# A change to a kernel

A Trainium2 kernel in Tile for eight cores. Each change is traced through the code before it is run; then its result is given, and at the end why.

## The inputs

From the reference program:

~~~python
D_MODEL = 1024
BATCH = 1
SEQ = 512
DEPTH = 1
HEAD_DIM = 64
A_HEADS = 8
A_WIDTH = A_HEADS * HEAD_DIM
DECAY_LORA = 64
ICLR_LORA = 64
GATE_LORA = 160
GN_EPS = 64e-5
B_HEADS = 8
B_WIDTH = B_HEADS * HEAD_DIM
MOBA_BLOCK = 256
MOBA_TOP_K = 3
MOBA_Q_CHUNK = 16
FFN_HIDDEN = ((8 * D_MODEL // 3 + 255) // 256) * 256
RMS_EPS = 1e-6
SHIFT_WIDTH = 3 * A_WIDTH + DECAY_LORA + ICLR_LORA + GATE_LORA
PROJ_WIDTH = SHIFT_WIDTH + 3 * B_WIDTH + 2 * D_MODEL
kernel_name = "hybrid_rwkv7_moba_gated_block"
_drawn_inputs = setup_float32
def setup_float32(seed: int = 0) -> dict:
    key = jax.random.key(0)
    ks = jax.random.split(key, 22)
    L = DEPTH
    f32 = jnp.float32
    def nrm(k, shape, scale):
        return jax.random.normal(k, shape, f32) * scale
    return {
        "x": nrm(ks[0], (BATCH, SEQ, D_MODEL), 1.0),
        "norm_mix_g": 1.0 + nrm(ks[1], (L, D_MODEL), 0.02),
        "w_in": nrm(ks[2], (L, D_MODEL, PROJ_WIDTH), D_MODEL ** -0.5),
        "mu_shift": jax.random.uniform(ks[3], (L, SHIFT_WIDTH), f32),
        "w0": jax.random.uniform(ks[4], (L, A_WIDTH), f32, -6.0, 0.0),
        "w_decay_up": nrm(ks[5], (L, DECAY_LORA, A_WIDTH), 0.5 * DECAY_LORA ** -0.5),
        "a0": nrm(ks[6], (L, A_WIDTH), 0.5),
        "w_iclr_up": nrm(ks[7], (L, ICLR_LORA, A_WIDTH), ICLR_LORA ** -0.5),
        "w_gate_up": nrm(ks[8], (L, GATE_LORA, A_WIDTH), GATE_LORA ** -0.5),
        "k_k": 0.85 + nrm(ks[9], (L, A_WIDTH), 0.05),
        "k_a": 1.0 + nrm(ks[10], (L, A_WIDTH), 0.05),
        "r_k": nrm(ks[11], (L, A_HEADS, HEAD_DIM), 0.1),
        "ln_x_w": 1.0 + nrm(ks[12], (L, A_WIDTH), 0.02),
        "ln_x_b": nrm(ks[13], (L, A_WIDTH), 0.02),
        "w_up_a": nrm(ks[14], (L, A_WIDTH, D_MODEL), A_WIDTH ** -0.5),
        "w_up_b": nrm(ks[15], (L, B_WIDTH, D_MODEL), B_WIDTH ** -0.5),
        "w_o": nrm(ks[16], (L, D_MODEL, D_MODEL), D_MODEL ** -0.5),
        "norm_ffn_g": 1.0 + nrm(ks[17], (L, D_MODEL), 0.02),
        "w_ffn_in": nrm(ks[18], (L, D_MODEL, 2 * FFN_HIDDEN), D_MODEL ** -0.5),
        "w_ffn_out": nrm(ks[19], (L, FFN_HIDDEN, D_MODEL), FFN_HIDDEN ** -0.5),
        "norm_final_g": 1.0 + nrm(ks[20], (D_MODEL,), 0.02),
    }
def setup_float32(seed=0):
    import zlib
    import numpy as np
    out = dict(_drawn_inputs(seed))
    spreads = {}
    factors = {'norm_mix_g': 3.801,
     'w_decay_up': 7.212,
     'k_k': 27.079,
     'k_a': 3.041,
     'ln_x_w': 61.998,
     'ln_x_b': 59.278,
     'norm_ffn_g': 11.659,
     'norm_final_g': 8.763}
    for name, (base, spread) in spreads.items():
        noise = np.random.default_rng([zlib.crc32(name.encode()), seed]).standard_normal(out[name].shape)
        drawn = base * np.exp(spread * noise) if base else spread * noise
        out[name] = __import__('jax').numpy.asarray(drawn.astype(out[name].dtype))
    for name, factor in factors.items():
        out[name] = (out[name] * factor).astype(out[name].dtype)
    return out
def setup_inputs():
    return {k: jnp.asarray(v).astype(jnp.bfloat16) for k, v in setup_float32(0).items()}
~~~

## The kernel

This version passes the check below. Parts that the changes do not touch are left out, as marked.

~~~python
import contextlib
import ml_dtypes
import numpy as np
import concourse.bass as bass
from concourse import mybir
BF = mybir.dt.bfloat16
F = mybir.dt.float32
ALU = mybir.AluOpType
ACT = mybir.ActivationFunctionType
KAPPA = 0.5 * float(np.exp(-0.5))
# ... lines 11 to 17 stand in the diff
        spec[n] = (None, None, eight)
    return spec
def _consts():
    p = np.arange(128)
    c = {}
    c["ident"] = np.eye(128)
# ... lines 24 to 34 left out
    c["shift"] = p[None, :] == p[:, None] + 1
    c["carry"] = (p[:, None] == 127) & (p[None, :] == 0)
# ... lines 37 to 45 left out
    cols, off = {}, 0
    for k, v in c.items():
        cols[k] = (off, v.shape[1])
        off += v.shape[1]
    arr = np.concatenate([np.asarray(v, np.float32) for v in c.values()], 1).astype(ml_dtypes.bfloat16)
    return arr, cols
def kernel(tc, ins, outs):
    nc = tc.nc
    out = outs[0]
    pid = nc.sync.partition_id()
    with contextlib.ExitStack() as st:
# ... lines 57 to 59 left out
        def S(shape, dt=BF, name=None, tag=None, bufs=1):
            cnt[0] += 1
            nm = f"{name or 's'}_{cnt[0]}"
            return sb.tile(shape, dt, name=nm, tag=tag or nm, bufs=bufs)
        BUFS = {"pj": 3, "ch": 4, "tp": 1}
        def PM(tag, shape=(128, 512), dt=F):
            cnt[0] += 1
            return pp.tile(list(shape), dt, name=f"{tag}_{cnt[0]}", tag=tag, bufs=BUFS[tag])
        sync, act, dve, pe, pool = nc.sync, nc.scalar, nc.vector, nc.tensor, nc.gpsimd
        mm = pe.matmul
        def load(dst, src, **kw):
# ... lines 71 to 97 stand in the diff
        mu = ins["mu_shift"][0]
        load(prm[0:64, 0:3], mu[0:1536].rearrange("(a h c) -> h c a", a=3, h=8)[bass.ds(pid, 1)].rearrange("h c a -> (h c) a"), allow_slow_non_contiguous=True)
        load(prm[:, 8:9], colv(mu[1536:1664]))
        for j, n in enumerate(("w0", "a0", "k_k", "k_a")):
            pool.dma_start(out=prm[0:64, 3 + j : 4 + j], in_=colv(ins[n][0]))
# ... lines 103 to 110 stand in the diff
        pool.dma_start(out=mugd[0:32, 1:2], in_=colv(mu[1792:1824]))
        man2 = tc.manual_schedule(engines={mybir.EngineType.PE, mybir.EngineType.Activation, mybir.EngineType.DVE, mybir.EngineType.Pool})
        man2.__enter__()
        dz = S([128, 512], name="dz")
        dve.memset(dz[:, 0:256], 0.0)
        pool.memset(dz[:, 256:512], 0.0)
        wm = PM("pj")
        def warm(n, cols_=512):
            for _ in range(n):
                mm(wm[:, 0:cols_], dz[:, 0:128], dz[:, 0:cols_], start=True, stop=True)
        warm(6)
        halfneg = S([128, 4], F, name="halfneg")
        pool.memset(halfneg[:], -0.5)
# ... lines 124 to 126 left out
        rmask = S([128, 256], BF, name="rmask")
# ... lines 128 to 132 left out
        dve.memset(QA[96:98, :], 1.0)
        pool.memset(c21[64:128, :], -0.5)
        Pt = [S([128, 4, 65], BF, name="Pt") for _ in range(2)]
        VB = [S([128, 2, 65], BF, name="VB") for _ in range(2)]
# ... lines 137 to 201 stand in the diff
        load(cst[:, 128:lo], cdram[:, 128:lo])
# ... lines 203 to 210 stand in the diff
            al[h, 0] = (pos % 256) * 2.0 ** -(h + 1)
            al[h, 1] = (pos // 256) * 256 * 2.0 ** -(h + 1)
        aldram = nc.inline_tensor(al.astype(ml_dtypes.bfloat16), name="alibi")
        load(KA[96:98, :], aldram[bass.ds(pid, 1)].rearrange("o r t -> (o r) t"))
        rkc = S([64, 1], name="rkc")
        load(rkc[:], colv(ins["r_k"][0].flatten()))
        lnw = S([128, 64], name="lnw")
# ... lines 218 to 252 stand in the diff
        om = S([128, 12], F, name="om")
        dve.tensor_scalar(om[:], prf[:], -1.0, 1.0, ALU.mult, ALU.add)
        hb = S([128, 2], F, name="hb")
        dve.tensor_scalar(hb[:], prf[:, 3:5], 0.5, None, ALU.mult)
        dve.tensor_scalar(c21[0:64, 0:1], prf[0:64, 6:7], 0.5, None, ALU.mult)
# ... lines 258 to 267 stand in the diff
        twd, thw, tha = H_([64, 256], BF, "twd"), H_([128, 256], F, "thw"), H_([128, 256], BF, "tha")
        cs, kkf, sq = H_([128, 256], F, "cs"), H_([128, 256], BF, "kkf"), H_([64, 256], BF, "sq")
        fac, kb, IP = H_([128, 256], BF, "fac"), H_([128, 256], BF, "kb"), H_([128, 256], BF, "IP")
        kn, KB, KBh = H_([128, 256], BF, "kn"), H_([128, 256], BF, "KB"), H_([128, 256], BF, "KBh")
        ssb, inv = H_([128, 2], F, "ssb"), H_([128, 2], F, "inv")
        AR = H_([128, 2, 2, 128], BF, "AR")
        DG = H_([64, 4, 64], BF, "DG")
        tsw, tsk = H_([128, 256], F, "tsw"), H_([128, 256], F, "tsk")
        psw, psk, psv, pwa, pss, pbk = ([None] * 2 for _ in range(6))
        c4 = lambda ap: ap.rearrange("p (c t) -> p c t", t=64)
# ... lines 278 to 299 stand in the diff
            pwa[n] = [PM("ch", (128, 256)) for _ in range(2)]
            for j, (lw, rh) in enumerate(((wda[0:64], twd[n][:]), (wda[64:128], wa[n][64:128, :]))):
                for o in (0, 64):
                    mm(pwa[n][j][o : o + 64, :], lw, rh, start=True, stop=True, skip_group_check=True)
        def th_(dst, n, j):
# ... lines 305 to 316 stand in the diff
                mm(pss[n][:, i : i + 1], sq[n][:, 128 * i : 128 * i + 128], onec[0:64, :], start=i == 0, stop=True, skip_group_check=True)
        def ssb_(n):
            dve.tensor_scalar(ssb[n][:], pss[n][:], 1e-24, None, ALU.max)
            pool.tensor_tensor(inv[n][:], ssb[n][:], halfneg[:, 0:2], ALU.pow)
        def plus1(n):
            dve.tensor_scalar(thw[n][:], thw[n][:], 1.0, None, ALU.add)
        def scan_(n):
            dve.tensor_tensor_scan(cs[n][:], rmask[:], thw[n][:], 0.0, ALU.mult, ALU.add)
        def fac_(n):
            pool.tensor_scalar(fac[n][:], tha[n][:], c21[:, 0:1], c21[:, 1:2], ALU.mult, ALU.add)
        def exps(n):
            act.activation(Pt[n][:, :, 1:65], c4(cs[n][:]), ACT.Exp, scale=-KAPPA)
            act.activation(IP[n][:], cs[n][:], ACT.Exp, scale=KAPPA)
        def bc_(n):
            pbk[n] = PM("ch", (128, 256))
            for i in range(2):
                mm(pbk[n][:, 128 * i : 128 * i + 128], inv[n][:, i : i + 1].to_broadcast([128, 128]), identf[:], start=i == 0, stop=True, skip_group_check=True)
        def knA(n):
            dve.tensor_tensor(kn[n][:], pbk[n][:], kkf[n][:], ALU.mult)
            dve.tensor_tensor(kb[n][0:64], kr[n][0:64], fac[n][0:64], ALU.mult)
        def knB(n):
# ... lines 338 to 360 stand in the diff
        psq = []
        def projq(ks):
# ... lines 363 to 422 stand in the diff
        lev = C("lev").rearrange("p (b s) -> p b s", b=4)
        mk = lambda k: C(k).unsqueeze(1).to_broadcast([128, 2, 128])
        pLs = [None] * 2
        def lmat(n):
            pL = pLs[n] = PM("ch", (128, 2, 2, 32))
            for a in range(2):
                for i in range(2):
                    for q in range(4):
# ... lines 431 to 433 left out
                        mm(pL[ts, a, i, :], x_ if a == 0 else y_, y_ if a == 0 else x_, start=(i == 0 and a == 0), stop=True, skip_group_check=True)
        def lmatv(n):
            pL = pLs[n]
            L01[n] = S([128, 2, 2, 32], name="L01")
            dve.tensor_tensor(L01[n][:], pL[:], C("lev01").rearrange("p (a s) -> p a s", a=2).unsqueeze(2).to_broadcast([128, 2, 2, 32]), ALU.mult)
            XX[n] = S([128, 2, 2, 32], name="XX")
            dve.tensor_tensor(XX[n][:].rearrange("p a i s -> p (a i) s"), L01[n][:].rearrange("p a i s -> p (a i) s"), C("i32").unsqueeze(1).to_broadcast([128, 4, 32]), ALU.add)
            Lb[n] = S([128, 4, 2, 32], name="Lb")
            dve.tensor_tensor(Lb[n][:], pL[:, 0].unsqueeze(1).to_broadcast([128, 4, 2, 32]), lev.unsqueeze(2).to_broadcast([128, 4, 2, 32]), ALU.mult)
        WTs = [None] * 2
        def lw(n, b):
            pW = PM("ch", (128, 2, 32))
            for i in range(2):
                for q in range(4):
                    ts = slice(32 * q, 32 * q + 32)
                    mm(pW[ts, i, :], Lb[n][ts, b, i, :], XX[n][ts, 1, i, :], start=i == 0, stop=True, tile_position=(32 * q, 32 * q), skip_group_check=True)
            WTs[n] = S([128, 2, 32], name="WT")
            act.copy(WTs[n][:], pW[:])
        def lx(n, b):
            WT = WTs[n]
            pX = PM("ch", (128, 2, 2, 32))
# ... lines 455 to 463 left out
        def mats(n, hp):
            p_ = PM("ch", (128, 2, 2, 64))
# ... lines 466 to 470 left out
            dst, m = (MD, "mMD") if hp == 0 else (LE, "mLE")
            dve.tensor_tensor(dst[n][:].rearrange("p i a t -> p i (a t)"), p_[:].rearrange("p i a t -> p i (a t)"), mk(m), ALU.mult)
        def aT_(n):
            p_ = PM("tp", (128, 2, 64), BF)
            for i in range(2):
                pe.transpose(p_[:, i, :], AR[n][0:64, i, 0, :], ident[0:64, 0:64])
            act.copy(G[n][:, :, 0:64], p_[:])
        def kbT_(n):
            p_ = PM("tp", (128, 2, 128), BF)
            for i in range(2):
                pe.transpose(p_[:, i, :], KBh[n][:, 128 * i : 128 * i + 128], ident)
            act.copy(KBt[n][:], p_[:])
        def mv_(n):
            p_ = PM("ch", (128, 2, 64))
            for i in range(2):
                for cs_, c in CK:
                    mm(p_[cs_, i, :], MD[n][cs_, i, 0, :], Vt[n][cs_, i, :], start=i == 0, stop=True, skip_group_check=True)
            act.copy(G[n][:, :, 64:128], p_[:])
        def scaleR(n, *hps):
            for hp in hps:
                pool.tensor_tensor(AR5(n)[hp : hp + 64, :, 1], i4v(kr[n][64:128, :]), P4(n)[64:128, :, :, 1:65], ALU.mult)
# ... lines 492 to 502 left out
        FT, H, GT = H_([64, 2, 2, 64], BF, "FT"), H_([64, 2, 2, 64], F, "H"), H_([64, 2, 128], BF, "GT")
        pY = [None] * 2
        def z0(n):
            pz = applyX(n, G[n])
            act.copy(Z0[n][:], pz[:])
        def g2_(n):
            pg = PM("ch", (128, 2, 128))
            for i in range(2):
                for cs_, c in CK:
                    mm(pg[cs_, i, :], LE[n][cs_, i, 0, :], Z0[n][cs_, i, :], start=i == 0, stop=True, skip_group_check=True)
            dve.tensor_tensor(G2[n][:], pg[:], G[n][:], ALU.add)
        def z1(n):
            pz = applyX(n, G2[n])
            act.copy(Z[n][:], pz[:])
        def trans(n):
            p2 = [PM("ch", (64, 2, 2, 64)) for _ in range(2)]
            for h in range(2):
                p_ = p2[h]
# ... lines 521 to 529 left out
        Sb = S([64, 8, 64], name="Sb")
# ... lines 531 to 537 left out
        add = S([128, 4, 64], name="add")
        def step(c):
            n, i, h = c // 4, (c // 2) % 2, c % 2
            pS = PM("ch", (64, 64))
            mm(pS[:], FT[n][:, i, h, :], Sb[:, c, :])
            dve.tensor_tensor(Sb[:, c + 1, :], pS[:], H[n][:, i, h, :], ALU.add)
# ... lines 544 to 555 left out
        def ychunk(c):
            n, i, h = c // 4, (c // 2) % 2, c % 2
            rs = slice(64 * h, 64 * h + 64)
            mm(pY[n][rs, i, :], GT[n][:, i, rs], Sb[:, c, :], start=False, stop=True, skip_group_check=True)
# ... lines 560 to 580 left out
        def bonus(n):
            pool.tensor_tensor(rk[n][:].rearrange("p (i t) -> p i t", i=2), AR[n][0:64, :, 1, :], KB[n][0:64].rearrange("p (i t) -> p i t", i=2), ALU.mult)
# ... lines 583 to 594 left out
        def qk_():
            act.activation(QA[0:64, :], psq[0][0:64, :], ACT.Copy, scale=0.125)
            act.copy(KA[0:64, :], psq[0][64:128, :])
        def score(i):
            n = 128 * (i + 1)
            pq = PM("pj", (128, n))
            mm(pq[:], QA[0:98, 128 * i : n], KA[0:98, 0:n], start=True, stop=False)
            mm(pq[:, 128 * i : n], ident, C("neg_qk"), start=False, stop=True)
            mxe = dve
            mxe.tensor_reduce(mx[:, i : i + 1], pq[:], mybir.AxisListType.X, ALU.max)
            mxe.tensor_scalar(mxb[:, i : i + 1], mx[:, i : i + 1], -1.0, None, ALU.mult)
        def maxrow():
            pmr = PM("pj")
            for i in range(4):
                mm(pmr[64:65, 128 * i : 128 * i + 128], mxb[:, i : i + 1], ident, start=i == 0, stop=True, skip_group_check=True)
            act.copy(QA[64:65, :], pmr[64:65, :])
        def att(j):
            n = 512 - 128 * j
            pk = PM("pj", (128, n))
            mm(pk[:], KA[0:98, 128 * j : 128 * j + 128], QA[0:98, 128 * j : 512], start=True, stop=False)
            mm(pk[:, 0:128], ident, C("neg_kq"), start=False, stop=True)
            pex[j] = S([128, n], name="pexp")
            act.activation(pex[j][:], pk[:], ACT.Exp)
        def pv(j):
            if j == 0:
                av["o"] = PM("pj", (128, 4, 65))
            for i in range(j, 4):
                mm(av["o"][:, i, :], pex[j][:, 128 * (i - j) : 128 * (i - j) + 128], VB[j // 2][:, j % 2, :], start=(i == 0 and j == 0), stop=i == j, skip_group_check=True)
            if j == 3:
                rec = S([128, 4], F, name="rec")
                dve.reciprocal(rec[:], av["o"][:, :, 64])
                dve.tensor_tensor(yab[:, :, 64:128], av["o"][:, :, 0:64], rec[:].unsqueeze(2).to_broadcast([128, 4, 64]), ALU.mult)
        sgT = S([128, 8, 2, 64], name="sgT")
        sgR = S([128, 8, 2, 64], name="sgR")
        pgt = {}
        def gate(j, ks):
# ... lines 631 to 637 stand in the diff
                pool.tensor_scalar(sgT[:, :, j, :], th[:].rearrange("p (s t) -> p s t", t=64), 0.5, 0.5, ALU.mult, ALU.add)
        def gate_x():
# ... lines 640 to 658 stand in the diff
                mm(pg_[:, r, :], wgu[:, 64 * r : 64 * r + 64], sgd[:, 0, :], start=r == 0, stop=False, skip_group_check=True)
                mm(pg_[:, r, :], wgu2[:, 64 * r : 64 * r + 64], sgd[0:32, 1, :], start=False, stop=True, skip_group_check=True)
            act.copy(gTo[:], pg_[:])
        def hi(f, *a):
# ... lines 663 to 668 left out
        def G_(n):
            for _ in range(n):
                j, k = gl.pop(0)
                gate(j, R(k, k + 1))
        def Wz(n):
# ... lines 674 to 760 stand in the diff
        ychunk(3)
        G_(1)
        step(5)
        stats(0)
        att(1)
        bonus2(0)
        G_(1)
        step(6)
        att(2)
        ychunk(4)
        ychunk(5)
        ychunk(6)
        ychunk(7)
        att(3)
        bonus2(1)
        stats(1)
        pv(0)
        pv(1)
        pv(2)
# ... lines 780 to 792 stand in the diff
        exchange(yR[:], yT[:], rearrange="R p (S f) -> S p R f")
        dve.tensor_tensor(yR[0:64], yR[0:64], gTo[:], ALU.mult)
        pu = [PM("pj", (128, 8, 64)) for _ in range(2)]
        mixT = S([128, 8, 64], name="mixT")
        for q in range(2):
            ds_ = slice(4 * q, 4 * q + 4)
            for dt in range(4 * q, 4 * q + 4):
                for r in range(8):
                    for j in range(2):
                        js = slice(64 * j, 64 * j + 64)
                        mm(pu[j][:, dt, :], wup[js, r, 128 * dt : 128 * dt + 128], yR[js, r, :], start=(dt == 0 and r == 0), stop=r == 7, skip_group_check=True)
# ... lines 804 to 807 left out
            dve.tensor_tensor(mixT[:, ds_], m1[:], m2[:], ALU.add)
        po = PM("ch", (128, 8, 64))
        for k in range(8):
            for dt in range(8):
                mm(po[:, dt, :], wo[:, k, 128 * dt : 128 * dt + 128], mixT[:, k, :], start=(k == 0 and dt == 0), stop=k == 7, skip_group_check=True)
# ... lines 813 to 815 left out
        pq1 = PM("ch", (64, 1))
        for q in range(2):
            ds_ = slice(4 * q, 4 * q + 4)
            dve.tensor_tensor(x1T[:, ds_], po[:, ds_], xoT[:, ds_], ALU.add)
            act.activation(sq1[:, ds_], x1T[:, ds_], ACT.Square, scale=1.0 / 32)
            for dt in range(4 * q, 4 * q + 4):
                mm(pq1[:], sq1[:, dt, :], onec[:], start=dt == 0, stop=dt == 7)
        dve.tensor_tensor(x1g[:], x1T[:], g2[:].unsqueeze(2).to_broadcast([128, 8, 64]), ALU.mult)
        ms2 = S([64, 1], F, name="ms2")
        dve.tensor_scalar(ms2[:], pq1[:], 1e-6, None, ALU.add)
# ... lines 826 to 835 left out
        TG = ("pj", "ch", "pj", "ch", "pj", "ch")
        aT = []
        for m in range(3):
            n = sizes[m]
            pgu = []
            for j in range(2):
                p_ = PM(TG[2 * m + j], (n, 512))
# ... lines 843 to 871 left out
        def ffn_out(p_):
            e = 0
            for tt in range(2):
                t = 2 * p_ + tt
                for h in range(2):
# ... lines 877 to 880 left out
                    dst = par[p_][:, tt, 512 * h : 512 * h + 512]
# ... lines 882 to 909 left out
~~~

## The check

Each version is built for the chip and then run in the instruction-level simulator with its race detector on. The run must end, and the outputs must be finite and agree with the reference within bounds. A version can fail by a data race, a semaphore race, a deadlock, NaN or inf, wrong values, a read of memory that it has not written, or a refusal by the build. The simulator fills memory that was never written with NaN and refuses most reads of bytes that still belong to an earlier tile. Tile gives a tile its slot at its first write; tiles of one tag take their slots in the order in which the code first writes them, while other ready work may be reordered; a deadlock over slots is found when the kernel is built.

## Change 1, to the kernel above

~~~diff
--- before.py
+++ after.py
@@ -11,7 +11,7 @@
 GROUPS = [list(range(8))]
 def input_shard_spec():
     eight = ("core_a", "core_b", "hbm")
-    spec = {"x": (None, eight, None), "w_ffn_out": (None, eight, None), "r_k": (None, eight, None)}
+    spec = {"w_ffn_out": (None, eight, None), "r_k": (None, eight, None)}
     for n in ("w0", "a0", "k_k", "k_a", "ln_x_w", "ln_x_b"):
         spec[n] = (None, eight)
     for n in ("w_decay_up", "w_iclr_up"):
@@ -71,27 +71,35 @@
             sync.dma_start(out=dst, in_=src, **kw)
         def colv(ap):
             return ap.rearrange("(p o) -> p o", o=1)
-        xt = S([64, 1024], name="xt")
-        load(xt[:], ins["x"][0])
         carr, ccol = _consts()
         cdram = nc.inline_tensor(carr, name="consts")
         cst = S([128, carr.shape[1]], name="cst")
-        load(cst[:, 0:128], cdram[:, 0:128])
+        xa = S([128, 4, 1024], name="xa")
+        xin = ins["x"][0].rearrange("(i p) d -> p i d", p=128)
+        w_in = ins["w_in"][0].rearrange("(k p) c -> p k c", p=128)
+        wl = S([128, 8, 128], name="wl")
+        load(xa[:, 0], xin[:, 0])
+        act.dma_start(out=cst[:, 0:128], in_=cdram[:, 0:128])
+        load(xa[:, 1], xin[:, 1])
+        load(wl[:], w_in[:, :, 1536:1664])
+        load(xa[:, 2], xin[:, 2])
+        load(xa[:, 3], xin[:, 3])
         def C(k):
             o, n = ccol[k]
             return cst[:, o : o + n]
         ident = C("ident")
         g1 = S([128, 8], name="g1")
-        load(g1[:], ins["norm_mix_g"][0].rearrange("(k p) -> p k", p=128), allow_slow_non_contiguous=True)
+        act.dma_start(out=g1[:], in_=ins["norm_mix_g"][0].rearrange("(k p) -> p k", p=128), allow_slow_non_contiguous=True)
         g2 = S([128, 8], name="g2")
-        w_in = ins["w_in"][0].rearrange("(k p) c -> p k c", p=128)
         def cols(base, n=64):
             return w_in[:, :, bass.ds(pid * n + base, n)]
-        wl = S([128, 8, 128], name="wl")
-        load(wl[:], w_in[:, :, 1536:1664])
         wkr = S([128, 8, 128], name="wkr")
         load(wkr[:, :, 0:64], cols(512))
         load(wkr[:, :, 64:128], cols(0))
+        wvv = S([128, 8, 192], name="wvv")
+        wvr = S([128, 8, 64], name="wvr")
+        muv = S([128, 64], name="muv")
+        load(wvr[:], cols(1024))
         prm = S([128, 12], name="prm")
         prf = S([128, 12], F, name="prf")
         pool.memset(prm[:], 0.0)
@@ -103,8 +111,6 @@
         wda = S([128, 64], name="wda")
         load(wda[0:64], ins["w_decay_up"][0])
         load(wda[64:128], ins["w_iclr_up"][0])
-        wgd = S([128, 8, 160], name="wgd")
-        load(wgd[:], w_in[:, :, 1664:1824])
         mugd = S([128, 2], name="mugd")
         pool.memset(mugd[:], 0.0)
         pool.dma_start(out=mugd[:, 0:1], in_=colv(mu[1664:1792]))
@@ -137,65 +143,54 @@
         for n in range(2):
             pool.memset(Pt[n][:, :, 0:1], 1.0)
             pool.memset(VB[n][:, :, 64:65], 1.0)
-        hT = S([128, 9, 512], name="hT", tag="hT")
-        dve.memset(hT[:, 0, :], 0.0)
+        hz = S([128, 8, 513], name="hz", tag="hT")
+        dve.memset(hz[:, :, 0:1], 0.0)
         identf = S([128, 128], F, name="identf")
         pool.tensor_copy(identf[:], ident)
         onec = S([128, 1], name="onec")
         pool.memset(onec[:], 1.0)
-        junk = S([64, 2, 512], BF, name="junk")
-        ss1 = S([64, 2], F, name="ss1")
-        act.activation(junk[:, 0, :], xt[:, 0:512], ACT.Square, scale=1.0 / 32, accum_out=ss1[:, 0:1])
-        dve.scalar_tensor_tensor(junk[:, 1, :], xt[:, 512:1024], 1.0 / 1024, xt[:, 512:1024], ALU.mult, ALU.mult, accum_out=ss1[:, 1:2])
-        ptx = PM("tp", (128, 8, 64), BF)
-        for k in range(8):
-            pe.transpose(ptx[:, k, :], xt[:, 128 * k : 128 * k + 128], ident[0:64, 0:64])
-        ms1 = S([64, 1], F, name="ms1")
-        dve.scalar_tensor_tensor(ms1[:], ss1[:, 1:2], 1e-6, ss1[:, 0:1], ALU.add, ALU.add)
-        rs1 = S([64, 1], F, name="rs1")
-        pool.tensor_tensor(rs1[:], ms1[:], halfneg[0:64, 0:1], ALU.pow)
-        xg = S([128, 8, 64], F, name="xg")
-        dve.tensor_tensor(xg[:], ptx[:], g1[:].unsqueeze(2).to_broadcast([128, 8, 64]), ALU.mult)
-        xoT = S([128, 8, 64], name="xoT")
-        act.copy(xoT[:], ptx[:])
-        pbc = PM("ch", (128, 64))
-        mm(pbc[:], rs1[:].to_broadcast([64, 128]), identf[0:64, 0:64])
-        hTo = S([128, 8, 64], name="hTo")
-        dve.tensor_tensor(hTo[:], xg[:], pbc[:].unsqueeze(1).to_broadcast([128, 8, 64]), ALU.mult)
-        pgd = PM("tp", (128, 2, 64))
-        for m, n in ((0, 128), (1, 32)):
-            for k in range(8):
-                mm(pgd[0:n, m, :], wgd[:, k, 128 * m : 128 * m + n], hTo[:, k, :], start=(m == 0 and k == 0), stop=k == 7, skip_group_check=True)
-        mgf = S([128, 2], F, name="mgf")
-        omg = S([128, 2], F, name="omg")
-        dve.tensor_copy(mgf[:], mugd[:])
-        dve.tensor_scalar(omg[:], mugd[:], -1.0, 1.0, ALU.mult, ALU.add)
-        lg = S([128, 2, 64], F, name="lg")
-        sg_ = S([128, 2, 64], F, name="sg_")
-        thg = S([128, 2, 64], F, name="thg")
-        for m, n in ((0, 128), (1, 32)):
-            act.activation(lg[0:n, m], pgd[0:n, m], ACT.Copy, scale=omg[0:n, m : m + 1])
-        for m, n in ((0, 128), (1, 32)):
-            dve.scalar_tensor_tensor(sg_[0:n, m, 1:64], pgd[0:n, m, 0:63], mgf[0:n, m : m + 1], lg[0:n, m, 1:64], ALU.mult, ALU.add)
-        warm(8)
+        junk = [S([128, 512], BF, name="junk") for _ in range(2)]
+        ss1 = S([128, 4, 2], F, name="ss1")
+        ms1 = S([128, 4], F, name="ms1")
+        rs1 = S([128, 4], F, name="rs1")
+        dg1 = [S([128, 128], name="dg1") for _ in range(4)]
+        ptx = {}
+        def nstat(i):
+            act.activation(junk[0][:], xa[:, i, 0:512], ACT.Square, scale=1.0 / 32, accum_out=ss1[:, i, 0:1])
+            dve.scalar_tensor_tensor(junk[1][:], xa[:, i, 512:1024], 1.0 / 1024, xa[:, i, 512:1024], ALU.mult, ALU.mult, accum_out=ss1[:, i, 1:2])
+            pool.tensor_scalar(ms1[:, i : i + 1], ss1[:, i, 0:1], ss1[:, i, 1:2], 1e-6, ALU.add, ALU.add)
+            pool.tensor_tensor(rs1[:, i : i + 1], ms1[:, i : i + 1], halfneg[:, 0:1], ALU.pow)
+            pool.tensor_scalar(dg1[i][:], ident, rs1[:, i : i + 1], None, ALU.mult)
+        def ntr(i):
+            for b in range(2):
+                pt = ptx[i, b] = PM("ch", (128, 4, 128))
+                for k in range(4):
+                    mm(pt[:, k, :], xa[:, i, 512 * b + 128 * k : 512 * b + 128 * k + 128], dg1[i][:], start=k == 0, stop=True, skip_group_check=True)
+        def nev(i):
+            o = 1 + 128 * i
+            dve.tensor_tensor(hz[:, 0:4, o : o + 128], ptx[i, 0][:], g1[:, 0:4].unsqueeze(2).to_broadcast([128, 4, 128]), ALU.mult)
+            for k in range(4):
+                act.activation(hz[:, 4 + k, o : o + 128], ptx[i, 1][:, k, :], ACT.Copy, scale=g1f[:, 4 + k : 5 + k])
+        g1f = S([128, 8], F, name="g1f")
+        nstat(0)
+        dve.tensor_copy(g1f[:], g1[:])
+        nstat(1)
+        ntr(0)
+        nstat(2)
+        nev(0)
+        ntr(1)
+        nstat(3)
+        nev(1)
         def exchange(dst, src, **pat):
             with tc.collective(replica_groups=GROUPS, shared_outs=[dst], sems=1) as cc:
                 (recv,) = cc.sems
                 inc = cc.remote_dma_broadcast_einops(dst, src, remote_sem=recv, **pat)
                 cc.wait_inc(recv, inc, acquire=[dst])
-        exchange(hT[:, 1:9], hTo[:].rearrange("p k t -> p (k t)"), repeat="R p f -> S p R f")
-        hTv = hT[:, 1:9].rearrange("p r (k t) -> p k r t", t=64)
-        scr = S([1, 8], name="scr")
         pairf = S([128, 128], F, name="pairf")
         pa_ = np.arange(128)
         pairnp = ((pa_[:, None] % 32 == pa_[None, :] % 32) & (pa_[:, None] // 64 == pa_[None, :] // 64)).astype(np.float32)
         pdram = nc.inline_tensor(pairnp, name="pairs")
-        load(scr[:], hTo[0:1, 0, 0:8])
-        wvv = S([128, 8, 192], name="wvv")
-        wvr = S([128, 8, 64], name="wvr")
-        muv = S([128, 64], name="muv")
         wqk = S([128, 8, 128], name="wqk")
-        load(wvr[:], cols(1024))
         load(muv[:], mu[bass.ds(pid * 64 + 1024, 64)].partition_broadcast(128))
         load(wvv[:, :, 64:128], cols(2848))
         lo = ccol["neg_qk"][0]
@@ -203,8 +198,6 @@
         load(wqk[:, :, 0:64], cols(1824))
         load(wqk[:, :, 64:128], cols(2336))
         load(cst[:, lo:], cdram[:, lo:])
-        hpv = S([128, 8], name="hpv")
-        load(hpv[:], hT[:, bass.ds(pid, 1), :].rearrange("p o (k t) -> p (o k) t", t=64)[:, :, 63], allow_slow_non_contiguous=True)
         pos = np.arange(512)
         al = np.zeros((8, 2, 512), np.float32)
         for h in range(8):
@@ -218,35 +211,8 @@
         lnb = S([128, 64], name="lnb")
         load(lnw[:], ins["ln_x_w"][0].partition_broadcast(128))
         load(lnb[:], ins["ln_x_b"][0].partition_broadcast(128))
-        wgu = S([128, 512], name="wgu")
-        wgu2 = S([32, 512], name="wgu2")
-        load(wgu[:], ins["w_gate_up"][0][0:128])
-        load(wgu2[:], ins["w_gate_up"][0][128:160])
-        wgt = S([128, 8, 2, 128], name="wgt")
-        for j in range(2):
-            load(wgt[:, :, j, :], cols(3360 + 1024 * j, 128))
-        wup = S([128, 8, 1024], name="wup", tag="wup")
-        for r in range(0, 8, 2):
-            for j, nm in enumerate(("w_up_a", "w_up_b")):
-                load(wup[64 * j : 64 * j + 64, r : r + 2], ins[nm][0].rearrange("(r p) c -> p r c", p=64)[:, r : r + 2])
-        load(g2[:], ins["norm_ffn_g"][0].rearrange("(k p) -> p k", p=128), allow_slow_non_contiguous=True)
-        wo = S([128, 8, 1024], name="wo")
-        for k in range(0, 8, 2):
-            load(wo[:, k : k + 2], ins["w_o"][0].rearrange("(k p) c -> p k c", p=128)[:, k : k + 2])
-        wfi = S([128, 8, 2, 352], name="wfi")
-        w_fi = ins["w_ffn_in"][0].rearrange("(k p) c -> p k c", p=128)
-        for k in range(0, 8, 4):
-            for j in range(2):
-                load(wfi[:, k : k + 4, j, :], w_fi[:, k : k + 4, bass.ds(pid * 352 + 2816 * j, 352)])
-        wfo = S([128, 3, 1024], name="wfo")
-        load(wfo[:, 0:2, :], ins["w_ffn_out"][0][0:256].rearrange("(k p) c -> p k c", p=128))
-        load(wfo[0:96, 2, :], ins["w_ffn_out"][0][256:352])
-        load(pairf[:], pdram[:, :])
-        gf = S([128, 512], name="gf")
-        for p_ in range(2):
-            for h in range(2):
-                o = 64 * p_ + 32 * h
-                load(gf[o : o + 32, :], ins["norm_final_g"][512 * h : 512 * h + 512].partition_broadcast(32))
+        wgd = S([128, 8, 160], name="wgd")
+        load(wgd[:], w_in[:, :, 1664:1824])
         dve.tensor_copy(prf[:], prm[:])
         dve.tensor_copy(prf[64:128, 3:6], prf[0:64, 3:6])
         dve.tensor_copy(prf[64:128, 1:2], prf[0:64, 0:1])
@@ -258,10 +224,9 @@
         dve.tensor_scalar(c21[0:64, 1:2], prf[0:64, 6:7], -0.5, 1.0, ALU.mult, ALU.add)
         pool.tensor_tensor(wvv[:, :, 128:192], wvr[:], muv[:].unsqueeze(1).to_broadcast([128, 8, 64]), ALU.mult)
         pool.tensor_tensor(wvv[:, :, 0:64], wvr[:], wvv[:, :, 128:192], ALU.subtract)
-        def proj(ps, w, lohi=(0, 512)):
-            r0, r1 = lohi[0] // 64, lohi[1] // 64
+        def proj(ps, w, n):
             for k in range(8):
-                mm(ps[:].rearrange("p (r t) -> p r t", t=64), w[:, k, :], hTv[:, k, r0:r1], start=k == 0, stop=k == 7)
+                mm(ps[:], w[:, k, :], hz[:, k, 256 * n : 256 * n + 257], start=k == 0, stop=k == 7)
         HS = [(0, 0, 256), (1, 256, 512)]
         H_ = lambda shape, dt, nm: [S(shape, dt, name=nm) for _ in range(2)]
         wa, kr = H_([128, 256], BF, "wa"), H_([128, 256], BF, "kr")
@@ -278,22 +243,18 @@
         i4v = lambda ap: ap.rearrange("p (i c t) -> p i c t", i=2, c=2)
         P4 = lambda n: Pt[n][:].rearrange("p (i c) t -> p i c t", c=2)
         AR5 = lambda n: AR[n][:].rearrange("p i a (c t) -> p i a c t", c=2)
-        def half(n):
-            return (256 * n, 256 * n + 256)
         def projw(n):
-            psw[n] = PM("pj", (128, 256))
-            proj(psw[n], wl, half(n))
+            psw[n] = PM("pj", (128, 257))
+            proj(psw[n], wl, n)
         def projk(n):
-            psk[n] = PM("pj", (128, 256))
-            proj(psk[n], wkr, half(n))
+            psk[n] = PM("pj", (128, 257))
+            proj(psk[n], wkr, n)
         def t_(dst, ps, j, n):
-            act.activation(dst[n][:], ps[n][:], ACT.Copy, scale=om[:, j : j + 1])
+            act.activation(dst[n][:], ps[n][:, 1:257], ACT.Copy, scale=om[:, j : j + 1])
+        def td_(dst, ps, j, n):
+            dve.tensor_scalar(dst[n][:], ps[n][:, 1:257], om[:, j : j + 1], None, ALU.mult)
         def sh_(o, t, ps, j, n):
-            dve.scalar_tensor_tensor(o[n][:, 1:256], ps[n][:, 0:255], prf[:, j : j + 1], t[n][:, 1:256], ALU.mult, ALU.add)
-            if n == 0:
-                dve.tensor_copy(o[0][:, 0:1], t[0][:, 0:1])
-            else:
-                dve.scalar_tensor_tensor(o[1][:, 0:1], ps[0][:, 255:256], prf[:, j : j + 1], t[1][:, 0:1], ALU.mult, ALU.add)
+            dve.scalar_tensor_tensor(o[n][:], ps[n][:, 0:256], prf[:, j : j + 1], t[n][:], ALU.mult, ALU.add)
         def twd_(n):
             act.activation(twd[n][:], wa[n][0:64, :], ACT.Tanh)
         def pwa_(n):
@@ -305,12 +266,10 @@
             act.activation(dst[n][:], pwa[n][j][:], ACT.Tanh, scale=0.5, bias=hb[:, j : j + 1])
         def sqa(n):
             act.activation(sq[n][:], kr[n][0:64], ACT.Square, scale=prf[0:64, 5:6])
+        def kku(n):
+            dve.tensor_scalar(kkf[n][64:128], kr[n][0:64], prf[0:64, 5:6], None, ALU.mult)
         def kkl(n):
             dve.tensor_scalar(kkf[n][0:64], kr[n][0:64], prf[0:64, 5:6], None, ALU.mult)
-        def kku(n):
-            act.activation(kkf[n][64:128], kr[n][0:64], ACT.Copy, scale=prf[0:64, 5:6])
-        def kup(n):
-            pool.tensor_scalar(kkf[n][64:128], kr[n][0:64], prf[0:64, 5:6], None, ALU.mult)
         def ssq_(n):
             pss[n] = PM("ch", (128, 2))
             for i in range(2):
@@ -338,23 +297,14 @@
             dve.tensor_tensor(kb[n][64:128], kn[n][64:128], fac[n][64:128], ALU.mult)
             dve.tensor_tensor(AR5(n)[:, :, 0], i4v(kn[n][:]), P4(n)[:, :, :, 0:64], ALU.mult)
             dve.tensor_tensor(KB[n][:], kb[n][:], IP[n][:], ALU.mult)
-        Vp = H_([128, 2, 64], BF, "Vp")
         Vt = H_([128, 2, 64], BF, "Vt")
-        hq = hT[:, 1:9].rearrange("p r (k t) -> p k r t", t=64)
         def projv(n, i, ks):
             if i == 0 and ks[0] == 0:
-                psv[n] = PM("pj", (128, 2, 192))
+                psv[n] = PM("pj", (128, 2, 128))
+            o = 128 * (2 * n + i)
             for k in ks:
-                for h in range(2):
-                    mm(psv[n][64 * h : 64 * h + 64, i, :], hq[:, k, 4 * n + 2 * i + h, :], wvv[:, k, :], start=(i == 0 and k == 0), stop=k == 7, skip_group_check=True)
-        def vp_(n):
-            act.copy(Vp[n][:], psv[n][:, :, 128:192])
-        def vs_(n):
-            for i in range(2):
-                mm(psv[n][:, i, 0:64], C("shift"), Vp[n][:, i, :], start=False, stop=True, skip_group_check=True)
-                if n or i:
-                    prev = Vp[0][:, 1, :] if i == 0 else Vp[n][:, 0, :]
-                    mm(psv[n][:, i, 0:64], C("carry"), prev, start=False, stop=True, skip_group_check=True)
+                mm(psv[n][:, i, :], hz[:, k, o + 1 : o + 129], wvv[:, k, 0:128], start=(i == 0 and k == 0), stop=k == 7, skip_group_check=True)
+                mm(psv[n][:, i, 0:64], hz[:, k, o : o + 128], wvv[:, k, 128:192], start=False, stop=k == 7, skip_group_check=True)
         def vc_(n):
             act.copy(Vt[n][:], psv[n][:, :, 0:64])
             act.copy(VB[n][:, :, 0:64], psv[n][:, :, 64:128])
@@ -363,60 +313,8 @@
             if ks[0] == 0:
                 psq.append(PM("pj"))
             for k in ks:
-                mm(psq[0][:].rearrange("p (r t) -> p r t", t=64), wqk[:, k, :], hTv[:, k], start=k == 0, stop=k == 7)
+                mm(psq[0][:], wqk[:, k, :], hz[:, k, 1:513], start=k == 0, stop=k == 7)
         R = lambda a_, b_: list(range(a_, b_))
-        def td_(dst, ps, j, n):
-            dve.tensor_scalar(dst[n][:], ps[n][:], om[:, j : j + 1], None, ALU.mult)
-        projw(0)
-        t_(tsw, psw, 8, 0)
-        sh_(wa, tsw, psw, 8, 0)
-        projw(1)
-        td_(tsw, psw, 8, 1)
-        twd_(0)
-        sh_(wa, tsw, psw, 8, 1)
-        projk(0)
-        pwa_(0)
-        t_(tsk, psk, 1, 0)
-        sh_(kr, tsk, psk, 1, 0)
-        th_(thw, 0, 0)
-        twd_(1)
-        projk(1)
-        pwa_(1)
-        plus1(0)
-        sqa(0)
-        kup(0)
-        kkl(0)
-        td_(tsk, psk, 1, 1)
-        th_(tha, 0, 1)
-        fac_(0)
-        projv(0, 0, R(0, 4))
-        ssq_(0)
-        projv(0, 0, R(4, 8))
-        sh_(kr, tsk, psk, 1, 1)
-        ssb_(0)
-        th_(thw, 1, 0)
-        scan_(0)
-        sqa(1)
-        projv(0, 1, R(0, 4))
-        kkl(1)
-        plus1(1)
-        th_(tha, 1, 1)
-        exps(0)
-        ssq_(1)
-        projv(0, 1, R(4, 6))
-        bc_(0)
-        ssb_(1)
-        scan_(1)
-        fac_(1)
-        projv(0, 1, R(6, 8))
-        projv(1, 0, R(0, 8))
-        knA(0)
-        exps(1)
-        kku(1)
-        vp_(0)
-        bc_(1)
-        knB(0)
-        knA(1)
         L01, Lb, XX = [None] * 2, [None] * 2, [None] * 2
         MD, LE = H_([128, 2, 2, 64], BF, "MD"), H_([128, 2, 2, 64], BF, "LE")
         G, KBt = H_([128, 2, 128], BF, "G"), H_([128, 2, 128], BF, "KBt")
@@ -631,7 +529,7 @@
             if ks[0] == 0:
                 pgt[j] = PM("pj")
             for k in ks:
-                mm(pgt[j][:].rearrange("p (r t) -> p r t", t=64), wgt[:, k, j, :], hTv[:, k], start=k == 0, stop=k == 7)
+                mm(pgt[j][:], wgt[:, k, j, :], hz[:, k, 1:513], start=k == 0, stop=k == 7)
             if ks[-1] == 7:
                 th = S([128, 512], name="gth", tag="gth", bufs=2)
                 act.activation(th[:], pgt[j][:], ACT.Tanh, scale=0.5)
@@ -640,19 +538,34 @@
             exchange(sgR[:].rearrange("p r j t -> p r (j t)"), sgT[:].rearrange("p s j t -> p (s j t)"), rearrange="R p (S f) -> S p R f")
         gTo = S([64, 8, 64], name="gTo")
         sgd = S([128, 2, 64], name="sgd")
-        pg0 = [None]
+        pgd = [None]
         def lora():
-            pg0[0] = PM("pj", (128, 2))
+            pgd[0] = PM("pj", (128, 2, 65))
             for m, n in ((0, 128), (1, 32)):
                 for k in range(8):
-                    mm(pg0[0][0:n, m : m + 1], wgd[:, k, 128 * m : 128 * m + n], hpv[:, k : k + 1], start=m == 0 and k == 0, stop=k == 7, skip_group_check=True)
+                    mm(pgd[0][0:n, m, :], wgd[:, k, 128 * m : 128 * m + n], hTo[:, k, :], start=(m == 0 and k == 0), stop=k == 7, skip_group_check=True)
         def lorav():
+            mgf = S([128, 2], F, name="mgf")
+            omg = S([128, 2], F, name="omg")
+            lg = S([128, 2, 64], F, name="lg")
+            sg_ = S([128, 2, 64], F, name="sg_")
+            thg = S([128, 2, 64], F, name="thg")
+            dve.tensor_copy(mgf[:], mugd[:])
+            dve.tensor_scalar(omg[:], mugd[:], -1.0, 1.0, ALU.mult, ALU.add)
             for m, n in ((0, 128), (1, 32)):
-                dve.scalar_tensor_tensor(sg_[0:n, m, 0:1], pg0[0][0:n, m : m + 1], mgf[0:n, m : m + 1], lg[0:n, m, 0:1], ALU.mult, ALU.add)
+                act.activation(lg[0:n, m], pgd[0][0:n, m, 1:65], ACT.Copy, scale=omg[0:n, m : m + 1])
+            for m, n in ((0, 128), (1, 32)):
+                dve.scalar_tensor_tensor(sg_[0:n, m], pgd[0][0:n, m, 0:64], mgf[0:n, m : m + 1], lg[0:n, m], ALU.mult, ALU.add)
             for m, n in ((0, 128), (1, 32)):
                 act.activation(thg[0:n, m], sg_[0:n, m], ACT.Tanh, scale=0.5)
             for m, n in ((0, 128), (1, 32)):
                 pool.tensor_scalar(sgd[0:n, m, :], thg[0:n, m], 0.5, 0.5, ALU.mult, ALU.add)
+        xoT = S([128, 8, 64], name="xoT")
+        def xtr():
+            p_ = PM("tp", (128, 8, 64), BF)
+            for k in range(8):
+                pe.transpose(p_[:, k, :], xt[:, 128 * k : 128 * k + 128], ident[0:64, 0:64])
+            act.copy(xoT[:], p_[:])
         def lora2():
             pg_ = PM("pj", (64, 8, 64))
             for r in range(8):
@@ -674,87 +587,163 @@
             j = 0 if gl[0][0] == 0 else 1
             for _ in range(n):
                 mm(pgt[j][:], dz[:, 0:128], dz[:], start=False, stop=False, skip_group_check=True)
+        projw(0)
+        t_(tsw, psw, 8, 0)
+        ntr(2)
+        nev(2)
+        sh_(wa, tsw, psw, 8, 0)
+        twd_(0)
+        projk(0)
+        ntr(3)
+        nev(3)
+        hTo = S([128, 8, 65], name="hTo")
+        load(hTo[:], hz[:, :, bass.ds(pid * 64, 65)])
+        xt = S([64, 1024], name="xt")
+        load(xt[:], ins["x"][0][bass.ds(pid * 64, 64), :])
+        wgu = S([128, 512], name="wgu")
+        wgu2 = S([32, 512], name="wgu2")
+        load(wgu[:], ins["w_gate_up"][0][0:128])
+        load(wgu2[:], ins["w_gate_up"][0][128:160])
+        wgt = S([128, 8, 2, 128], name="wgt")
+        for j in range(2):
+            load(wgt[:, :, j, :], cols(3360 + 1024 * j, 128))
+        wup = S([128, 8, 1024], name="wup", tag="wup")
+        for r in range(0, 8, 2):
+            for j, nm in enumerate(("w_up_a", "w_up_b")):
+                load(wup[64 * j : 64 * j + 64, r : r + 2], ins[nm][0].rearrange("(r p) c -> p r c", p=64)[:, r : r + 2])
+        load(g2[:], ins["norm_ffn_g"][0].rearrange("(k p) -> p k", p=128), allow_slow_non_contiguous=True)
+        wo = S([128, 8, 1024], name="wo")
+        for k in range(0, 8, 2):
+            load(wo[:, k : k + 2], ins["w_o"][0].rearrange("(k p) c -> p k c", p=128)[:, k : k + 2])
+        wfi = S([128, 8, 2, 352], name="wfi")
+        w_fi = ins["w_ffn_in"][0].rearrange("(k p) c -> p k c", p=128)
+        for k in range(0, 8, 4):
+            for j in range(2):
+                load(wfi[:, k : k + 4, j, :], w_fi[:, k : k + 4, bass.ds(pid * 352 + 2816 * j, 352)])
+        wfo = S([128, 3, 1024], name="wfo")
+        load(wfo[:, 0:2, :], ins["w_ffn_out"][0][0:256].rearrange("(k p) c -> p k c", p=128))
+        load(wfo[0:96, 2, :], ins["w_ffn_out"][0][256:352])
+        load(pairf[:], pdram[:, :])
+        gf = S([128, 512], name="gf")
+        for p_ in range(2):
+            for h in range(2):
+                o = 64 * p_ + 32 * h
+                load(gf[o : o + 32, :], ins["norm_final_g"][512 * h : 512 * h + 512].partition_broadcast(32))
+        t_(tsk, psk, 1, 0)
+        pwa_(0)
+        sh_(kr, tsk, psk, 1, 0)
+        projw(1)
+        th_(thw, 0, 0)
+        td_(tsw, psw, 8, 1)
+        plus1(0)
+        sqa(0)
+        kku(0)
+        kkl(0)
+        sh_(wa, tsw, psw, 8, 1)
+        projk(1)
+        th_(tha, 0, 1)
+        fac_(0)
+        ssq_(0)
+        ssb_(0)
+        scan_(0)
+        twd_(1)
+        td_(tsk, psk, 1, 1)
+        pwa_(1)
+        sh_(kr, tsk, psk, 1, 1)
+        exps(0)
+        projv(0, 0, R(0, 4))
+        bc_(0)
+        th_(thw, 1, 0)
+        sqa(1)
+        plus1(1)
+        kku(1)
+        kkl(1)
+        knA(0)
+        th_(tha, 1, 1)
+        projv(0, 0, R(4, 8))
+        ssq_(1)
+        ssb_(1)
+        knB(0)
+        scan_(1)
+        fac_(1)
+        projv(0, 1, R(0, 8))
+        exps(1)
         lmat(0)
+        lmatv(0)
+        bc_(1)
+        vc_(0)
+        scaleR(0, 0)
+        knA(1)
+        projv(1, 0, R(0, 4))
+        lw(0, 0)
         knB(1)
-        lmatv(0)
-        projv(1, 1, R(0, 8))
+        projv(1, 0, R(4, 8))
+        lx(0, 0)
         lmat(1)
         lmatv(1)
-        vs_(0)
-        vc_(0)
-        scaleR(0, 0)
-        vp_(1)
+        projv(1, 1, R(0, 4))
         scaleR(1, 0)
-        lw(0, 0)
+        lw(0, 1)
+        projv(1, 1, R(4, 8))
+        lx(0, 1)
+        lw(1, 0)
+        vc_(1)
         scaleR(0, 64)
+        projq(R(0, 2))
+        lw(0, 2)
+        lx(1, 0)
+        projq(R(2, 4))
         scaleR(1, 64)
-        projq(R(0, 1))
-        vs_(1)
-        projq(R(1, 2))
-        lx(0, 0)
-        vc_(1)
-        projq(R(2, 4))
+        mats(0, 0)
+        lx(0, 2)
+        lw(1, 1)
+        projq(R(4, 6))
         scaleP(0)
-        lw(0, 1)
-        lw(1, 0)
-        projq(R(4, 6))
+        aT_(0)
+        lw(0, 3)
+        lx(1, 1)
+        projq(R(6, 8))
+        qk_()
+        mv_(0)
+        lx(0, 3)
+        lw(1, 2)
         scaleP(1)
-        lx(0, 1)
-        lx(1, 0)
-        projq(R(6, 8))
-        mats(0, 0)
-        lw(0, 2)
-        lw(1, 1)
-        qk_()
-        aT_(0)
         mats(1, 0)
+        mats(0, 64)
+        z0(0)
+        lx(1, 2)
         G_(1)
-        lx(0, 2)
-        lx(1, 1)
         aT_(1)
+        kbT_(0)
+        g2_(0)
+        lw(1, 3)
+        mv_(1)
+        score(0)
+        z1(0)
+        lx(1, 3)
         G_(1)
+        mats(1, 64)
+        score(1)
+        trans(0)
+        z0(1)
         bonus(0)
-        lw(0, 3)
-        lw(1, 2)
-        mv_(0)
-        G_(1)
-        mats(0, 64)
-        bonus(1)
-        lx(0, 3)
-        lx(1, 2)
-        mv_(1)
-        kbT_(0)
-        mats(1, 64)
-        G_(1)
-        z0(0)
-        lw(1, 3)
-        score(0)
-        G_(1)
-        g2_(0)
-        lx(1, 3)
         kbT_(1)
-        G_(1)
-        score(1)
-        z1(0)
-        z0(1)
         score(2)
-        G_(1)
-        trans(0)
+        dve.tensor_copy(Sb[:, 1, :], H[0][:, 0, 0, :])
+        step(1)
         g2_(1)
-        dve.tensor_copy(Sb[:, 1, :], H[0][:, 0, 0, :])
-        score(3)
-        G_(1)
-        step(1)
-        z1(1)
         ybase(0)
         G_(1)
         step(2)
+        z1(1)
+        bonus(1)
+        score(3)
+        step(3)
         trans(1)
+        ychunk(1)
         maxrow()
-        step(3)
-        ychunk(1)
+        G_(1)
         ybase(1)
-        G_(1)
         step(4)
         att(0)
         ychunk(2)
@@ -780,13 +769,14 @@
         pv(3)
         yout(0)
         ytr(0)
-        lora()
-        G_(4)
+        G_(10)
         yout(1)
         ytr(1)
         gate_x()
+        lora()
         lorav()
         lora2()
+        xtr()
         man2.__exit__(None, None, None)
         warm2 = dz
         yR = S([128, 8, 64], name="yR")
~~~

### Trace

1. The diff, hunk by hunk.
 - Spec: `x` is no longer sharded.
 - Loads: the old `xt` goes. `xa` [128,4,1024] is loaded by four DMAs; `cst[:, 0:128]` and `g1` move to the Activation queue; `wvv`, `wvr`, `muv` are allocated early; `wgd` moves later.
 - Norm: `hT` becomes `hz` [128,8,513] under tag `hT`. `nstat`, `ntr`, `nev` replace the own-rows norm, with two `ch` banks per `i`. The first `exchange` call, `scr` and `hpv` go.
 - Projections: `proj` reads 257 columns; `psw`, `psk` are (128,257); `t_`, `td_`, `sh_` shift by slicing.
 - V: `psv` is (128,2,128); the `vp_`, `vs_` helpers go.
 - Gates: `projq` and `gate` read `hz[:, k, 1:513]`; `lora` makes `pgd` (128,2,65) from a new `hTo` [128,8,65]; `xtr` makes `xoT`.
 - Order: much of the manual sequence is rewritten, with late loads inside it and `G_(10)`.

2. Input rows. With the spec entry removed, `ins["x"][0]` is [512,1024] on each core, so `"(i p) d -> p i d"` gives i = 0..3. The late `ins["x"][0][bass.ds(pid * 64, 64), :]` for pid 7 covers rows 448..511. Both are in bounds.

3. Statistics. `accum_out=ss1[:, i, 0:1]` holds the sum of (x/32)², which is the sum/1024 over the first half; the DVE line holds the same over the second. `pool.tensor_scalar(ms1..., ss1[:, i, 0:1], ss1[:, i, 1:2], 1e-6, ALU.add, ALU.add)` gives mean plus eps in fp32, and the pow gives rs. `halfneg` and `ident` are written earlier. All Pool operands are in SBUF, so the Trainium skill's PSUM rule (GpSimd cannot touch it) is kept.

4. Transposition. `mm(pt[:, k, :], xa[...128 columns], dg1[i][:])` is xa.T @ diag(rs): feature rows, token columns, scaled per token. Is the bank shared wrongly by four groups? The bank is 4·128·4 = 2048 bytes, and `start=k == 0` is true once. The Trainium skill's PSUM page says `first_mm` clears the whole bank's bits, so k = 1..3 find clear bits and overwrite disjoint columns. Correct. rs is rounded to bf16 in `dg1`, a relative error of at most about 0.4 percent, the size of the rounding that h gets anyway.

5. Evacuation. `o = 1 + 128 * i`: i=0 fills columns 1..128, i=1 129..256, i=3 385..512; `dve.memset(hz[:, :, 0:1], 0.0)` fills column 0. DVE writes k = 0..3 from `ptx[i, 0]`, ACT k = 4..7 from `ptx[i, 1]`: separate tiles, hence separate banks. `g1f` is bound before the first `nev` call and written on DVE after `nstat(0)`, ahead of `nev(0)`. All 513 columns have a writer.

6. Does `projw(0)` read columns not yet written? It reads 0..256, and `nev(0)`, `nev(1)` precede it. `projw(1)` reads 256..512, and follows `nev(3)`. 257 fp32 is 1028 bytes, one bank. `sh_` uses `ps[n][:, 0:256]`, the previous token; for n=0 column 0 is zero times the weight, hence zero; for n=1 column 0 is token 255. The shift matches the removed special cases.

7. V. For n=0,i=0, o=0; for n=1,i=1, o=384, reading 385..512 and 384..511. `wvv[:, k, 0:128]` is v(1-mu) then attention v; `wvv[:, k, 128:192]` is v·mu, added to columns 0..63 from the previous token. Only the first matmul of the bank has start; i=1 overwrites at its first matmul, then adds. `vc_(0)` follows `projv(0, 1, R(0, 8))`, and `vc_(1)` follows both `projv(1, 1, ...)` calls. `wvv[:, :, 64:128]` comes by DMA and the other thirds by Pool, both written earlier in the code.

8. Slots of `pj`, three of them. Order: `wm`, psw0, psk0, psw1, psk1, psv0, psv1, psq, pgt0, scores. psw1 follows the last `warm`; psk1 needs psw0 freed, whose last reader `sh_(wa, tsw, psw, 8, 0)` is earlier; psv0 follows `sh_(kr, ..., 0)`; psv1 follows `vc_(0)`. With pgt0 open, score, maxrow, att and `av` use at most two more. No cycle.

9. Slots of `ch`, four of them. ptx takes two per i: i=0 and i=1 fill four, and i=2 comes after `nev(0)`, `nev(1)`. Later pwa0 (two), pss0, then pwa1 (two) and pbk0; pwa0 ends at `th_(tha, 0, 1)`, pss0 at `ssb_(0)`. `ssq_(1)` follows `th_(tha, 1, 1)` and `knA(0)`. `lmat` banks end at `lmatv`. Every release is issued before the need. `ybase`, `applyX` and part of `trans` are left out; at `trans(1)` pY[0] was already open in the old order.

10. Order in the chain. Each `lx(n, b)` follows its `lw(n, b)` and precedes `lw(n, b+1)`, so `WTs[n]` is not replaced early. `z0(0)` comes after `aT_(0)`, `mv_(0)`, `lx(0, 3)`; `z0(1)` after `aT_(1)`, `mv_(1)`, `lx(1, 3)`. `mats(n, 64)` precedes `g2_(n)`, `kbT_(n)` precedes `trans(n)`, and `trans(1)` precedes `step(4)`. `score(3)` precedes `maxrow()`, which rewrites `QA[64:65, :]`. `ychunk(1)` follows `ybase(0)` and the copy into `Sb[:, 1, :]`.

11. Count of gates: new calls give 4 before the printed `ychunk(3)`, then 2, then 10, hence 16. The old total was 10+2+4 = 16, so `gl` empties exactly and `sgT` is complete before `gate_x()`.

12. Own-token copy. `load(hTo[:], hz[:, :, bass.ds(pid * 64, 65)])`: for pid 7, columns 448..512, in bounds; index 0 is the token before. It is traced after `nev(3)`, so the tracked dependency holds it until `hz` is whole. Could it stall the Sync queue into a cycle? `nev(3)` needs `xa`, `cst` and `g1`, and the work written ahead of it on its engines needs `wl`, `wkr` and `prm`, all loaded before, so no. `pgd[0][0:n, m, 0:64]` against `1:65` is again the shift. m=1 relies on bits cleared by m=0, which spans all four quadrants.

13. Remaining names. `xt` is loaded before `xtr()`, `xoT` is written there before `x1T` reads it, and `mgf`, `omg`, `lg`, `sg_` are all made in `lorav`. `kku` on DVE keeps its input and scalar on partition 0. The removed exchange took no reader with it: `hTv`, `hq` and `hpv` have no printed use left. Later exchanges carry their own `wait_inc(recv, inc, acquire=[dst])`. SBUF growth is about 8 KiB for `xa` plus small tiles, against removed `xg`, `Vp` and a smaller `hz`.

14. Weighing. No fault is met on any printed line. The riskiest new access is the dynamic read of `hz` into `hTo`; it is closed by its place after `nev(3)` and by 448+65 = 513. Residual doubt rests on slot pressure in left-out lines and the bf16 rs. The forecast is a pass.

Verdict before the run: it passes the check (chance of passing: 82 in 100).

### Result

The version passed the check.

## Why change 1 passed

A near version read memory that it had not written, or went out of bounds:

~~~text
concourse.bass_interp.WorkerFailure: Worker process crashed during simulation: 5 (exit code 1), 6 (exit code 1), 7 (exit code 1), 8 (exit code 1)
Worker 5 raised RuntimeError: Attempt to read data for sbuf tensor hz_25_170 (id: 29) accessed memory that's partially uninitialized
(The other workers' errors are in this exception's `raised`, and on stderr.)
~~~

From that version to this one:

~~~diff
--- before.py
+++ after.py
@@ -214,37 +214,4 @@
         wgd = S([128, 8, 160], name="wgd")
         load(wgd[:], w_in[:, :, 1664:1824])
-        hTo = S([128, 8, 65], name="hTo")
-        load(hTo[:], hz[:, :, bass.ds(pid * 64, 65)])
-        xt = S([64, 1024], name="xt")
-        load(xt[:], ins["x"][0][bass.ds(pid * 64, 64), :])
-        wgu = S([128, 512], name="wgu")
-        wgu2 = S([32, 512], name="wgu2")
-        load(wgu[:], ins["w_gate_up"][0][0:128])
-        load(wgu2[:], ins["w_gate_up"][0][128:160])
-        wgt = S([128, 8, 2, 128], name="wgt")
-        for j in range(2):
-            load(wgt[:, :, j, :], cols(3360 + 1024 * j, 128))
-        wup = S([128, 8, 1024], name="wup", tag="wup")
-        for r in range(0, 8, 2):
-            for j, nm in enumerate(("w_up_a", "w_up_b")):
-                load(wup[64 * j : 64 * j + 64, r : r + 2], ins[nm][0].rearrange("(r p) c -> p r c", p=64)[:, r : r + 2])
-        load(g2[:], ins["norm_ffn_g"][0].rearrange("(k p) -> p k", p=128), allow_slow_non_contiguous=True)
-        wo = S([128, 8, 1024], name="wo")
-        for k in range(0, 8, 2):
-            load(wo[:, k : k + 2], ins["w_o"][0].rearrange("(k p) c -> p k c", p=128)[:, k : k + 2])
-        wfi = S([128, 8, 2, 352], name="wfi")
-        w_fi = ins["w_ffn_in"][0].rearrange("(k p) c -> p k c", p=128)
-        for k in range(0, 8, 4):
-            for j in range(2):
-                load(wfi[:, k : k + 4, j, :], w_fi[:, k : k + 4, bass.ds(pid * 352 + 2816 * j, 352)])
-        wfo = S([128, 3, 1024], name="wfo")
-        load(wfo[:, 0:2, :], ins["w_ffn_out"][0][0:256].rearrange("(k p) c -> p k c", p=128))
-        load(wfo[0:96, 2, :], ins["w_ffn_out"][0][256:352])
-        load(pairf[:], pdram[:, :])
-        gf = S([128, 512], name="gf")
-        for p_ in range(2):
-            for h in range(2):
-                o = 64 * p_ + 32 * h
-                load(gf[o : o + 32, :], ins["norm_final_g"][512 * h : 512 * h + 512].partition_broadcast(32))
         dve.tensor_copy(prf[:], prm[:])
         dve.tensor_copy(prf[64:128, 3:6], prf[0:64, 3:6])
@@ -630,4 +597,37 @@
         ntr(3)
         nev(3)
+        hTo = S([128, 8, 65], name="hTo")
+        load(hTo[:], hz[:, :, bass.ds(pid * 64, 65)])
+        xt = S([64, 1024], name="xt")
+        load(xt[:], ins["x"][0][bass.ds(pid * 64, 64), :])
+        wgu = S([128, 512], name="wgu")
+        wgu2 = S([32, 512], name="wgu2")
+        load(wgu[:], ins["w_gate_up"][0][0:128])
+        load(wgu2[:], ins["w_gate_up"][0][128:160])
+        wgt = S([128, 8, 2, 128], name="wgt")
+        for j in range(2):
+            load(wgt[:, :, j, :], cols(3360 + 1024 * j, 128))
+        wup = S([128, 8, 1024], name="wup", tag="wup")
+        for r in range(0, 8, 2):
+            for j, nm in enumerate(("w_up_a", "w_up_b")):
+                load(wup[64 * j : 64 * j + 64, r : r + 2], ins[nm][0].rearrange("(r p) c -> p r c", p=64)[:, r : r + 2])
+        load(g2[:], ins["norm_ffn_g"][0].rearrange("(k p) -> p k", p=128), allow_slow_non_contiguous=True)
+        wo = S([128, 8, 1024], name="wo")
+        for k in range(0, 8, 2):
+            load(wo[:, k : k + 2], ins["w_o"][0].rearrange("(k p) c -> p k c", p=128)[:, k : k + 2])
+        wfi = S([128, 8, 2, 352], name="wfi")
+        w_fi = ins["w_ffn_in"][0].rearrange("(k p) c -> p k c", p=128)
+        for k in range(0, 8, 4):
+            for j in range(2):
+                load(wfi[:, k : k + 4, j, :], w_fi[:, k : k + 4, bass.ds(pid * 352 + 2816 * j, 352)])
+        wfo = S([128, 3, 1024], name="wfo")
+        load(wfo[:, 0:2, :], ins["w_ffn_out"][0][0:256].rearrange("(k p) c -> p k c", p=128))
+        load(wfo[0:96, 2, :], ins["w_ffn_out"][0][256:352])
+        load(pairf[:], pdram[:, :])
+        gf = S([128, 512], name="gf")
+        for p_ in range(2):
+            for h in range(2):
+                o = 64 * p_ + 32 * h
+                load(gf[o : o + 32, :], ins["norm_final_g"][512 * h : 512 * h + 512].partition_broadcast(32))
         t_(tsk, psk, 1, 0)
         pwa_(0)
~~~

The likeliest place to break was the new read of the core's own tokens, `load(hTo[:], hz[:, :, bass.ds(pid * 64, 65)])`. Tile orders an access behind the writes traced before it; a read traced ahead of a write gets no wait on that write. Here the line stands after `nev(3)`, and `nev(0)` to `nev(3)` plus `dve.memset(hz[:, :, 0:1], 0.0)` fill columns 0 to 512, so every slice, up to 448..512 for pid 7, has been written.

In the near version the same line stood right after the `wgd` load, where the code had traced only `nev(0)` and `nev(1)`: columns 0..256. Worker 5 failed on `hz` as "partially uninitialized". If workers count from 1, as "8" suggests, worker 5 is pid 4, reading 256..320, of which only 256 was written; pids 5 to 7 start at 320 or later. Pids 0 to 3 end at 256 or earlier, which fits workers 5 to 8 being the ones listed. The numbering from 1 is likely, not stated.

The rule comes from the code's order and the message. The same move carried the late weight loads along, behind `hTo` in the code; nothing the load of `hTo` waits for comes after it there.

The trace in hindsight. Step 12 decided it: "traced after `nev(3)`, so the tracked dependency holds it until `hz` is whole".

Step 11's count holds. Before `ychunk(3)` there are four printed calls in the new order (after `lx(1, 2)`, `lx(1, 3)`, `ybase(0)`, `maxrow()`), then two, then ten: 16, so that total is right. Its "old total was 10+2+4" also recounts: ten calls, two, `G_(4)`. 

Steps 8 to 10 rest partly on left-out lines (`ybase`, `applyX`, `lx`, `mats`). The pass settles, for the simulator, the doubts over slots and the bf16 scale; the chip was not run.

To carry over. When a tile is filled in pieces over a hand-ordered sequence, check that a read at a core-dependent offset is traced after the last piece, using the highest core's slice.
